# A change to a kernel

A Trainium2 kernel in Tile. Each change is traced through the code before it is run; then its result is given, and at the end why.

## The inputs

From the reference program:

~~~python
D_MODEL = 1024
BATCH = 1
SEQ = 1024
DEPTH = 2
GRID_W = 64
CTX_LEN = 256
N_MIXERS = 2
HEAD_DIM = 64
NORM_EPS = 1e-6
ATTN_SCALE = HEAD_DIM ** -0.5
A_HEADS = 16
A_KV_HEADS = 4
A_GROUP = A_HEADS // A_KV_HEADS
A_WIDTH = A_HEADS * HEAD_DIM
A_KV_WIDTH = A_KV_HEADS * HEAD_DIM
A_IN = 2 * A_WIDTH + 2 * A_KV_WIDTH
ROPE_THETA = 10000.0
ROPE_AXIS_DIM = HEAD_DIM // 2
ROPE_HALF = ROPE_AXIS_DIM // 2
Q_BLOCK = 128
B_HEADS = 16
B_WIDTH = B_HEADS * HEAD_DIM
B_IN = 4 * B_WIDTH
WIN_R = 8
WIN_C = 16
N_A_LAYERS = (DEPTH + N_MIXERS - 1) // N_MIXERS
N_B_LAYERS = DEPTH // N_MIXERS
kernel_name = "hybrid_gqa_natten_prefix_dit"
_drawn_inputs = setup_inputs
def setup_inputs(seed: int = 0) -> dict:
    key = jax.random.key(seed)
    ks = jax.random.split(key, 20)
    f32 = jnp.float32
    d = D_MODEL
    nrm = lambda k, shp, s: (jax.random.normal(k, shp, f32) * s)
    return {
        "x": nrm(ks[0], (BATCH, SEQ, d), 1.0),
        "c": nrm(ks[1], (BATCH, d), 1.0),
        "ctx": nrm(ks[2], (BATCH, CTX_LEN, d), 1.0),
        "c_ctx": nrm(ks[3], (d,), 1.0),
        "norm_g": 1.0 + nrm(ks[4], (DEPTH, d), 0.02),
        "w_mod": nrm(ks[5], (DEPTH, d, 3 * d), 0.5 * d ** -0.5),
        "b_mod": nrm(ks[6], (DEPTH, 3 * d), 0.01),
        "a_w_in": nrm(ks[7], (N_A_LAYERS, d, A_IN), d ** -0.5),
        "a_q_norm_g": 1.0 + nrm(ks[8], (N_A_LAYERS, HEAD_DIM), 0.02),
        "a_k_norm_g": 1.0 + nrm(ks[9], (N_A_LAYERS, HEAD_DIM), 0.02),
        "a_w_out": nrm(ks[10], (N_A_LAYERS, A_WIDTH, d), A_WIDTH ** -0.5),
        "b_w_in": nrm(ks[11], (N_B_LAYERS, d, B_IN), d ** -0.5),
        "b_rpb": nrm(ks[12], (N_B_LAYERS, B_HEADS, 2 * WIN_R - 1, 2 * WIN_C - 1), 0.02),
        "b_w_out": nrm(ks[13], (N_B_LAYERS, B_WIDTH, d), B_WIDTH ** -0.5),
        "final_norm_g": 1.0 + nrm(ks[14], (d,), 0.02),
    }
def setup_inputs(seed=0):
    import zlib
    import numpy as np
    out = dict(_drawn_inputs(seed))
    spreads = {}
    factors = {'ctx': 3.171,
     'norm_g': 8.0,
     'b_mod': 8.0,
     'a_q_norm_g': 8.0,
     'a_k_norm_g': 8.0,
     'b_rpb': 59.029,
     'final_norm_g': 8.337}
    for name, (base, spread) in spreads.items():
        noise = np.random.default_rng([zlib.crc32(name.encode()), seed]).standard_normal(out[name].shape)
        drawn = base * np.exp(spread * noise) if base else spread * noise
        out[name] = __import__('jax').numpy.asarray(drawn.astype(out[name].dtype))
    for name, factor in factors.items():
        out[name] = (out[name] * factor).astype(out[name].dtype)
    return out
~~~

## The kernel

This version passes the check below. Parts that the changes do not touch are left out, as marked.

~~~python
from contextlib import ExitStack
import numpy as np
import concourse.bass as bass
import concourse.tile as tile
from concourse import mybir
from concourse.masks import make_identity
from concourse._compat import with_exitstack
F32 = mybir.dt.float32
F16 = mybir.dt.float16
BF16 = mybir.dt.bfloat16
AF = mybir.ActivationFunctionType
ALU = mybir.AluOpType
AX = mybir.AxisListType
PSUM = bass.MemoryType.PSUM
DRAM = bass.MemoryType.DRAM
P = 128
D = 1024
KT = D // P
NX = 8
NC = 2
NT = NX + NC
TOK = NT * P
HD = 64
NH = 16
NKV = 4
EPS = 1e-6
WS = 32.0
# ... lines 28 to 33 stand in the diff
        it = min(live, key=lambda e: e[1] + e[2] * e[3])
        try:
            c = next(it[0])
            it[3] += c
            yield c
        except StopIteration:
            live.remove(it)
def once(f):
    f()
    yield 1.0
def run_all(g):
    for _ in g:
# ... lines 46 to 52 stand in the diff
    com = ctx.enter_context(tc.tile_pool(name="com", bufs=2))
    dram = ctx.enter_context(tc.tile_pool(name="dram", bufs=1, space=DRAM))
    psum = ctx.enter_context(tc.tile_pool(name="psum", bufs=2, space=PSUM))
    def ps_pj(name, dt=F32, shape=(P, 512)):
        return psum.tile(list(shape), dt, name=name, tag="pj", bufs=2)
    def ps_mx(name, dt=F32, shape=(P, 512)):
        return psum.tile(list(shape), dt, name=name, tag="mx", bufs=2)
    def ps_st(name):
        return psum.tile([P, 512], F32, name=name, tag="st", bufs=2)
    def ps_pv(name):
        return psum.tile([P, 4, 65], F32, name=name, tag="pv", bufs=2)
    start_order = ExitStack()
    start_order.enter_context(tc.manual_schedule(engines={mybir.EngineType.SP}))
    idf = main.tile([P, P], F32, name="idf")
    make_identity(nc, idf)
    id16 = main.tile([P, P], F16, name="id16")
# ... lines 69 to 72 left out
    S.dma_start(cct, cc)
    cth = main.tile([P, 2 * KT], F32, name="cth")
    S.activation(cth, cct, AF.Tanh, scale=0.5)
    s2 = main.tile([P, KT, 32], F32, name="s2")
    G.memset(s2, 0.0)
    V.scalar_tensor_tensor(s2[:, :, 0:2], cth.rearrange("p (a b) -> p a b", b=2), 1.0,
                           cct.rearrange("p (a b) -> p a b", b=2), op0=ALU.add, op1=ALU.mult)
    sel = main.tile([P, 2], F32, name="sel")
    S.dma_start(sel, sel_c)
    ng = main.tile([P, 2, KT], F32, name="ng")
    S.dma_start(ng, norm_g)
    bsc = main.tile([P, 2, 2, KT], F32, name="bsc")
    S.dma_start(bsc, b_cols)
    gb = main.tile([P, 2, KT], F32, name="gb")
    V.scalar_tensor_tensor(gb.rearrange("p a b -> p (a b)"), bsc[:, 1].rearrange("p a b -> p (a b)"), 1.0,
                           ng.rearrange("p a b -> p (a b)"), op0=ALU.add, op1=ALU.mult)
# ... lines 89 to 92 left out
    gate_d = dram.tile([2, 2, D], F32, name="gate_d")
    def mod_cols(l, kt, pool=None):
        if pool is not None:
# ... lines 96 to 102 left out
        else:
            tiles = []
            for j in range(KT // 2):
                st = com.tile([P, 2, 2, P], F32, name=f"wm{l}{kt}{j}", tag="stage", bufs=4)
# ... lines 107 to 110 left out
        ps = (ps_mx if l == 0 else ps_pj)(f"pm{l}{kt}", shape=(P, 2, P))
# ... lines 112 to 121 left out
    def mod_gates(l):
        ps = ps_pj(f"pmg{l}")
        for step in range(KT // 2):
            for j in range(4):
                kt, n = 2 * step + j // 2, j % 2
                st = com.tile([P, 512], F32, name=f"wg{l}{step}{j}", tag="stage", bufs=4)
# ... lines 128 to 139 left out
    def rstd_from(pool, ss, n, mul, add, tag):
        ms = pool.tile([P, 8], F32, name="ms_" + tag, tag="ms" + tag, bufs=2)
        V.tensor_scalar(ms[:, 0:n], ss, mul, add, op0=ALU.mult, op1=ALU.add)
        rs = pool.tile([P, 8], F32, name="rs_" + tag, tag="rs" + tag, bufs=2)
        G.tensor_tensor(rs[:, 0:n], ms[:, 0:n], mhalf[:, 0:n], op=ALU.pow)
        return rs
    def ln_tile(pool, xt, l, s, hi, lo, c0, nm):
        jk = pool.tile([P, D], BF16, name="xj" + nm, tag="xj", bufs=1)
        ss = pool.tile([P, 1], F32, name="lss" + nm, tag="lss", bufs=2)
        S.activation(jk, xt, AF.Square, accum_out=ss)
        rs = rstd_from(pool, ss, 1, 1.0 / D, EPS, "ln")
        V.tensor_scalar_mul(xt, xt, rs[:, 0:1])
        for hf in range(2):
# ... lines 153 to 166 left out
        st = com.tile([P, 512], F32, name="ws" + nm, tag="stage", bufs=4)
# ... lines 168 to 170 left out
        S.activation(h, st, AF.Copy, scale=WS)
        V.scalar_tensor_tensor(o, st, WS, h, op0=ALU.mult, op1=ALU.subtract)
# ... lines 173 to 175 left out
        for kt in range(KT):
# ... lines 177 to 193 left out
    k1 = ap.tile([P, NKV, TOK], F16, name="k1")
    k2 = ap.tile([P, NKV, TOK], F16, name="k2")
    v1 = ap.tile([P, NT, NKV, 129], F16, name="v1")
# ... lines 197 to 211 left out
        G.tensor_tensor(sq, qn, qn, op=ALU.mult)
        ss = pool.tile([P, 4], F32, name="qss" + nm, tag="qss", bufs=2)
        V.tensor_reduce(ss, sq, axis=AX.X, op=ALU.add)
        rs = rstd_from(pool, ss, n, 1.0 / HD, EPS * WS * WS, "q")
# ... lines 216 to 239 left out
    lp = lpool.enter_context(tc.tile_pool(name="lpool", bufs=1))
# ... lines 241 to 269 left out
        xt = xstage[t // 4][:, t % 4] if t < NX else lp.tile([P, D], F32, name=f"xt{t}", tag="xt", bufs=2)
        DM.dma_start(xt, x[t * P:(t + 1) * P, :] if t < NX else cx[(t - NX) * P:(t - NX + 1) * P, :])
        jk = lp.tile([P, D], BF16, name=f"xj{t}", tag="xj", bufs=1)
        ss = lp.tile([P, 1], F32, name=f"xss{t}", tag="lss", bufs=2)
        S.activation(jk, xt, AF.Square, accum_out=ss)
        rs = rstd_from(lp, ss, 1, 1.0 / D, EPS, "ln")
# ... lines 276 to 279 left out
        ps = ps_pj(f"pl{t0}{kt}", shape=(P, n, P))
# ... lines 281 to 292 left out
        vv = ps[:, 256:512].rearrange("p (h d) -> p h d", d=HD)
# ... lines 294 to 306 left out
        return psum.tile([P, 512], F32, name=f"pkv{t}", tag=tag, bufs=2)
# ... lines 308 to 311 left out
    for kt in range(KT):
# ... lines 313 to 330 left out
    for kt in range(KT):
# ... lines 332 to 335 left out
    hold = {}
# ... lines 337 to 346 left out
        for kt in range(KT):
# ... lines 348 to 356 left out
    aq = apool2.enter_context(tc.tile_pool(name="aq", bufs=2))
    NPAIR = NH // 2
# ... lines 359 to 362 left out
    def a_proj(u, at):
        q16s = {}
        def mm(b):
# ... lines 366 to 370 left out
                    aq.tile([P, n, 2, P], F16, name=f"{w}{u}{pt_}", tag=f"{w}{pt_}", bufs=2) for w in ("q1", "q2")
# ... lines 372 to 374 left out
            ps = ps_pj(f"pa{u}{b}", shape=(P, 2, 2, P))
# ... lines 376 to 392 left out
        def post(b):
            q1, q2 = pairs[(u, b // 2)][0:2]
# ... lines 395 to 399 left out
        def mgen(b):
            q1, _, _, mxs = pairs[(u, b // 2)]
            g = u // 2
            for i in range(2):
                if b < NX // 2:
                    for t in (2 * (b % 2), 2 * (b % 2) + 1):
                        for ch in range(2):
                            pm = ps_mx(f"pm{u}{b}{i}{t}{ch}")
# ... lines 408 to 411 left out
                pm = ps_mx(f"pmc{u}{b}{i}", shape=(P, 2, 256))
                t0 = 2 * (b % 2)
# ... lines 414 to 418 left out
        def rows(pt_):
            q2, mxs = pairs[(u, pt_)][1], pairs[(u, pt_)][3]
            n = PTN[pt_]
            for i in range(2):
                if pt_ < 2:
                    mx = aq.tile([P, 4], F32, name=f"mx{u}{pt_}{i}", tag="mxa", bufs=2)
                    V.tensor_reduce(mx, mxs[i], axis=AX.X, op=ALU.max)
                else:
                    mx = mxs[i][:, :, 2]
                nm16 = aq.tile([P, 4], F16, name=f"nm{u}{pt_}{i}", tag="nm", bufs=2)
                V.tensor_scalar(nm16[:, 0:n], mx[:, 0:n], -1.0, CSH, op0=ALU.mult, op1=ALU.add)
                put_rows(nm16, [q2[64:65, :, i, :]], n, f"{u}{pt_}{i}")
                yield 200
        items = []
        for b in range(NT // 2):
# ... lines 434 to 439 left out
            items.append((mm(b), v, v + w, 5120))
            items.append((post(b), vp, vp + 0.01, 220))
            items.append((mgen(b), vm, vm + mw, m))
            if b in (1, 3, 4):
                items.append((rows(b // 2), vm + mw + 0.01, vm + mw + 0.02, 400))
        return items
    def put_rows(nm16, dst, ntile, nm):
        for k, d in enumerate(dst):
            n = min(4, ntile - 4 * k)
            pr = ps_mx(f"pr{nm}{k}")
            for j in range(n):
                T.matmul(pr[64:65, j * P:(j + 1) * P], nm16[:, 4 * k + j:4 * k + j + 1], id16, start=True, stop=True)
            S.copy(d, pr[64:65, 0:n * P].rearrange("p (t q) -> p t q", q=P))
    def o_evict(pool, pv, og, n, sz, t0, i, nm):
        rs = pool.tile([P, 4], F32, name="ors" + nm, tag="ors", bufs=2)
        V.reciprocal(rs[:, 0:n], pv[:, 0:n, 64])
        for t in range(n):
            V.scalar_tensor_tensor(og[:, t, i * HD:(i + 1) * HD], pv[:, t, 0:HD], rs[:, t:t + 1],
                                   sz[:, t0 + t, i * HD:(i + 1) * HD], op0=ALU.mult, op1=ALU.mult)
    nsplit = [0]
    def p_split(hi, lo, p32, every=7):
        nsplit[0] += 1
        eng = V if nsplit[0] % every == 0 else G
        eng.tensor_tensor(lo, p32, hi, op=ALU.subtract)
    def pv_mm(pv, hi, lo, v, n, first, last):
        for t in range(n):
            c = slice(t * P, (t + 1) * P)
            T.matmul(pv[:, t, :], hi[:, c], v[:, 0:65], start=first and t == 0, stop=False)
            T.matmul(pv[:, t, 0:HD], hi[:, c], v[:, 65:129], start=False, stop=False)
            T.matmul(pv[:, t, :], lo[:, c], v[:, 0:65], start=False, stop=last and t == n - 1)
# ... lines 470 to 478 stand in the diff
                                       src[:, 0:n].rearrange("p t f -> p (t f)"))
            return
        po = psum.tile([P, 4, P], F32, name="po" + nm, tag="pv", bufs=2)
        for t in range(n):
            T.transpose(po[:, t, :], og[:, t, :], idf)
        pf = po[:, 0:n].rearrange("p t q -> p (t q)")
        S.copy(hi[:, u, c], pf)
        V.tensor_tensor(lo[:, u, c], pf, hi[:, u, c], op=ALU.subtract)
    og_t = {}
    def a_att(u, pt_):
        q1, q2, sz, _ = pairs[(u, pt_)]
        g = u // 2
        n = PTN[pt_]
        pend = []
        def flush(lag):
            while len(pend) > lag:
                pend.pop(0)()
        def p_tiles(st, nm):
            ph = aq.tile([P, 512], F16, name="ph" + nm, tag="ph", bufs=5)
            S.activation(ph, st, AF.Exp)
            p32 = aq.tile([P, 512], F32, name="pf" + nm, tag="pf", bufs=3)
            S.activation(p32, st, AF.Exp)
            pl = aq.tile([P, 512], F16, name="pl" + nm, tag="pl", bufs=5)
            p_split(ph, pl, p32, 6)
            return ph, pl
        og = aq.tile([P, 4, P], F32, name=f"og{u}{pt_}", tag="og", bufs=2)
        for i in range(2):
            pvs = ps_pv(f"pv{u}{i}{pt_}")
            if pt_ < 2:
                for kt in range(NT):
                    st = ps_st(f"st{u}{i}{pt_}{kt}")
                    kc = slice(kt * P, (kt + 1) * P)
                    so = st.rearrange("p (t q) -> p t q", q=P)
                    T.matmul(so, k1[:, g, kc], q1[:, :, i, :], start=True, stop=False)
                    T.matmul(so, k2[0:65, g, kc], q2[0:65, :, i, :], start=False, stop=True)
                    ph, pl = p_tiles(st, f"{u}{i}{pt_}{kt}")
                    pend.append(lambda pvs=pvs, ph=ph, pl=pl, kt=kt: pv_mm(
                        pvs, ph, pl, v1[:, kt, g, :], 4, kt == 0, kt == NT - 1))
                    flush(3)
                    yield 800
            else:
                st = ps_st(f"stc{u}{i}")
                for j in range(2):
                    kc = slice((NX + j) * P, (NX + j + 1) * P)
                    o = st[:, j * 256:(j + 1) * 256].rearrange("p (t q) -> p t q", q=P)
                    T.matmul(o, k1[:, g, kc], q1[:, :, i, :], start=True, stop=False)
                    T.matmul(o, k2[0:65, g, kc], q2[0:65, :, i, :], start=False, stop=True)
                ph, pl = p_tiles(st, f"c{u}{i}")
# ... lines 527 to 532 left out
            def fin(pvs=pvs, i=i):
                o_evict(aq, pvs, og, n, sz, 0, i, f"{u}{i}{pt_}")
                if i == 1:
                    if pt_ < 2:
                        o_out(aq, og, 4, o_hi, o_lo, u, pt_ * 512, f"{u}{pt_}")
                    else:
                        o_out(aq, og, 2, oc_hi, oc_lo, u, 0, f"{u}c")
# ... lines 540 to 546 left out
        for hf in range(2):
# ... lines 548 to 556 left out
    items = a_proj(0, -first)
# ... lines 558 to 567 left out
    for kt in range(KT):
        v = 2.1 + 0.5 * kt + (0.0 if kt % 2 == 0 else -0.1)
        items.append((once(lambda kt=kt: mod_cols(1, kt)), v, v + 0.01, 1))
# ... lines 571 to 578 left out
    def a_out(t, halves=(0, 1), tag="st"):
        op = ops["op"]
        s = 0 if t < NX else 1
        if gts.get("s") != s:
            gts["s"], gts["t"] = s, op.tile([P, D], F32, name=f"gt{t}", tag="gt", bufs=1)
            DM.dma_start(gts["t"], gate_d[0, s:s + 1, :].broadcast_to([P, D]))
        if t not in x1s:
            x1s[t] = op.tile([P, D], F32, name=f"x1{t}", tag="x1", bufs=4)
            DM.dma_start(x1s[t], x[t * P:(t + 1) * P, :] if t < NX else cx[(t - NX) * P:(t - NX + 1) * P, :])
        x1 = x1s[t]
        oh, ol = (o_hi, o_lo) if t < NX else (oc_hi, oc_lo)
        c = slice(t * P, (t + 1) * P) if t < NX else slice((t - NX) * P, (t - NX + 1) * P)
        for hf in halves:
            ps = psum.tile([P, 512], F32, name=f"poa{t}{hf}", tag=tag, bufs=2)
            hc = slice(hf * 512, (hf + 1) * 512)
            w = wout["a"][hf]
            n = 0
            for kt in range(KT):
                for a, b in ((0, 0), (0, 1), (1, 0)):
                    T.matmul(ps, (oh, ol)[a][:, kt, c], w[b][:, kt, :], start=n == 0, stop=n == 3 * KT - 1)
                    n += 1
                yield 640
            tm = op.tile([P, 512], F32, name=f"tm{t}{hf}", tag="tm", bufs=2)
            V.tensor_tensor(tm, ps, gts["t"][:, hc], op=ALU.mult)
            G.tensor_tensor(x1[:, hc], x1[:, hc], tm, op=ALU.add)
        if t < NX and halves[-1] == 1:
            DM.dma_start(x1_d[t * P:(t + 1) * P, :], x1)
    items.append((load_wout(a_w_out, "a"), 7.3, 7.47, 1600))
    items.append((once(open_out), 7.36, 7.37, 1))
    OV, OW = 7.4, 0.12
    for hf in range(2):
        for t in range(4):
            v = OV + OW * (4 * hf + t)
            items.append((a_out(t, (hf,), tag="pj"), v, v + OW, 5120))
    run_all(timeline(items))
    apool2.close()
    apool.close()
    bpool = ctx.enter_context(tc.tile_pool(name="bpool", bufs=1))
    hb_hi = bpool.tile([P, KT, TOK], F16, name="hb_hi")
    hb_lo = bpool.tile([P, KT, TOK], F16, name="hb_lo")
    tc.swap_default_side()
    lnpool = ExitStack()
    lnp = lnpool.enter_context(tc.tile_pool(name="lnpool", bufs=1))
    tc.swap_default_side()
    def b_ln(t):
        yield from ln_tile(lnp, x1s[t], 1, 0 if t < NX else 1, hb_hi, hb_lo, t * P, f"b{t}")
# ... lines 625 to 652 stand in the diff
        for kt in range(KT):
            def src(st, kt=kt):
                a = b_w_in[kt * P:(kt + 1) * P, u * P:u * P + 1]
                DM.dma_start(st.rearrange("p (r c) -> p r c", c=P),
                             bass.AP(a.tensor, a.offset, [[4 * D, P], [D, 4], [1, P]]))
            load_w(wb[u], src, kt, 1, 512, f"b{u}{kt}")
            yield 1.0
# ... lines 660 to 673 stand in the diff
            for kt in range(KT):
                for a, b in ((0, 0), (0, 1), (1, 0)):
                    T.matmul(ps[:, 0:n], wt[a][:, kt, which * P:(which + 1) * P], hb[b][:, kt, c0:c0 + n],
                             start=m == 0, stop=m == 3 * KT - 1)
                    m += 1
# ... lines 679 to 700 stand in the diff
                t = 2 * b + j
                m = 0
                for kt in range(KT):
                    for a, w in ((0, 0), (0, 1), (1, 0)):
                        if b < NX // 2:
                            T.matmul(ps[:, :, j, :], hb[a][:, kt, t * P:(t + 1) * P], wt[w][:, kt, 256:512],
                                     start=m == 0, stop=m == 3 * KT - 1)
                        else:
                            T.matmul(ps[:, 0, j, :], hb[a][:, kt, t * P:(t + 1) * P], wt[w][:, kt, 256:384],
                                     start=m == 0, stop=m == 3 * KT - 1)
                        m += 1
                        if m % 3 == 0:
                            yield 320
# ... lines 714 to 833 stand in the diff
            if step[0] == "l":
                yield from b_ln(t)
            else:
                for hf in ((0, 1) if len(step) == 2 else (int(step[2]),)):
                    run_all(a_out(t, (hf,), "pv" if (t + hf) % 2 else "st"))
                    yield 5120
    run_all(steps("l0 o8 l1 o9 l2 o4 l3 l8 o50 l9 o60 l4 o70"))
    items = [(steps("o51 o61 l5 o71 l6 l7"), 0, 0.8, 5120 * 3 + 450 * 6), (b_load(0), 0.05, 0.6, 8),
             (b_qk(0), 0.82, 1.8, 23040)]
    run_all(timeline(items))
    lnpool.close()
    opool.close()
    ypool.close()
    tc.swap_default_side()
# ... lines 848 to 875 stand in the diff
    fin_c = {}
    def b_out(t, tag):
        if not fin_c:
            fin_c["g1"] = bq.tile([P, D], F32, name="g1", tag="sz")
            DM.dma_start(fin_c["g1"], gate_d[1, 0:1, :].broadcast_to([P, D]))
            fin_c["fg"] = bq.tile([P, D], F32, name="fg", tag="q1")
# ... lines 882 to 889 stand in the diff
        for hf in range(2):
            ps = psum.tile([P, 512], F32, name=f"pob{t}{hf}", tag=tag, bufs=2)
            hc = slice(hf * 512, (hf + 1) * 512)
            n = 0
            for kt in range(KT):
                for a, b in ((0, 0), (0, 1), (1, 0)):
                    T.matmul(ps, (ob_hi, ob_lo)[a][:, kt, c], wout["b"][hf][b][:, kt, :], start=n == 0,
                             stop=n == 3 * KT - 1)
                    n += 1
# ... lines 899 to 911 stand in the diff
        items.append((b_out(t, "st"), 7.35 + 0.25 * t, 7.6 + 0.25 * t, 10240))
    run_all(timeline(items))
def _tables():
    idx = np.arange(GW * GR)
    col, row = idx // GR, idx % GR
    inv = (np.float32(10000.0) ** (-np.arange(0, 32, 2, dtype=np.float32) / np.float32(32))).astype(np.float32)
    ang = np.stack([row.astype(np.float32)[:, None] * inv, col.astype(np.float32)[:, None] * inv], 1)
    cos, sin = np.cos(ang), np.sin(ang)
    c64 = np.stack([cos, cos], 2).reshape(-1, HD)
    s64 = np.stack([sin, -sin], 2).reshape(-1, HD)
    lay = lambda a: np.ascontiguousarray(a.reshape(NX, P, HD).transpose(1, 0, 2)).astype(np.float32)
    p = np.arange(P)
    c_, r_ = p // GR, p % GR
    r0 = np.clip(r_ - 4, 0, 8)
    rowok = (r_[None, :] >= r0[:, None]) & (r_[None, :] < r0[:, None] + 8)
    lt = c_[None, :] < c_[:, None]
    q = np.zeros((P, 5, P), bool)
    q[:, 0] = rowok
    q[:, 1] = rowok & ~lt
# ... lines 931 to 952 stand in the diff
        "cx": i["ctx"][0],
        "cc": np.stack([i["c"][0], i["c_ctx"]], -1).reshape(KT, P, 2).transpose(1, 0, 2).reshape(P, 2 * KT),
        "norm_g": i["norm_g"].reshape(2, KT, P).transpose(2, 0, 1),
        "b_cols": i["b_mod"][:, 0:2 * D].reshape(2, 2, KT, P).transpose(3, 1, 0, 2),
        "sel_c": (np.arange(P)[:, None] % 32 == np.arange(2)[None, :]).astype(np.float32),
        "w_mod": i["w_mod"],
        "b_mod": i["b_mod"],
        "a_w_in": i["a_w_in"][0],
        "a_qg": i["a_q_norm_g"],
        "a_kg": i["a_k_norm_g"],
# ... lines 963 to 975 stand in the diff
    for name, a in arrs.items():
        a = np.ascontiguousarray(a)
        arrays[f"in_{name}"] = a
        args.append(nc.dram_tensor(f"in_{name}", a.shape, _mybir.dt.from_np(a.dtype), kind="ExternalInput").ap())
    args.append(nc.dram_tensor("out_0", (GR * GW, D), _mybir.dt.float32, kind="ExternalOutput").ap())
    with _tile.TileContext(nc, schedule_with_timeline_sim=True) as tc:
        trunk_kernel(tc, *args)
    r = _run(nc, [arrays], core_ids=[0])
    o = np.asarray(r.results[0]["out_0"])
    return np.ascontiguousarray(o.reshape(GW, GR, D).transpose(1, 0, 2)).reshape(1, GR * GW, D)
~~~

## The check

Each version is built for the chip and then run in the instruction-level simulator with its race detector on. The run must end, and the outputs must be finite and agree with the reference within bounds. A version can fail by a data race, a semaphore race, a deadlock, NaN or inf, wrong values, a read of memory that it has not written, or a refusal by the build. The simulator fills memory that was never written with NaN and refuses most reads of bytes that still belong to an earlier tile. Tile gives a tile its slot at its first write; tiles of one tag take their slots in the order in which the code first writes them, while other ready work may be reordered; a deadlock over slots is found when the kernel is built. The race detector takes semaphore waits and drains, with what follows from them, as order. Queue order serves between TensorE's matmuls and transposes, except in the row-tile case below; on another engine it does not order a compute instruction's write after an earlier compute instruction's read, whatever the distance. It also counts as data races, when nothing orders them, two engines on one PSUM bank and 32-partition quadrant, reads included; two matmuls from different row tiles of one tiling mode into one bank and quadrant; and two Pool instructions in which different Q7 cores both read or both write the same 16 partitions, the cores being counted from each operand's start partition. A wait on an engine's compute instruction covers its earlier compute instructions. Most reads of SBUF or PSUM bytes last written under another tensor's name are refused, padding included.

## Change 1, to the kernel above

~~~diff
--- before.py
+++ after.py
@@ -28,6 +28,8 @@
 CSH = 3.0
 NEG = -1.0e30
 GW, GR = 64, 16
+BEV, BLAG = 3, 2
+BP0, BP1 = -0.05, 0.92
 def timeline(items):
     live = [[g, float(a), (float(b) - a) / tot, 0.0] for g, a, b, tot in items]
     while live:
@@ -46,7 +48,7 @@
         pass
 @with_exitstack
 def trunk_kernel(ctx, tc, x, cx, cc, norm_g, b_cols, sel_c, w_mod, b_mod, a_w_in, a_qg, a_kg, a_w_out,
-                 b_w_in, rpb, rpbf, b_w_out, fin_g, cos_t, sin_t, mask_q, mask_k, out):
+                 b_w_in, rpb, b_w_out, fin_g, cos_t, sin_t, mask_q, out):
     nc = tc.nc
     V, S, G, T, DM = nc.vector, nc.scalar, nc.gpsimd, nc.tensor, nc.sync
     main = ctx.enter_context(tc.tile_pool(name="main", bufs=1))
@@ -470,9 +472,9 @@
     def o_out(pool, og, n, hi, lo, u, c0, nm):
         c = slice(c0, c0 + n * P)
         if u < NPAIR - 1:
-            oh = pool.tile([P, 4, P], F16, name="oh" + nm, tag="oh" if pool is aq else "ch", bufs=1 if pool is aq else 2)
+            oh = pool.tile([P, 4, P], F16, name="oh" + nm, tag="oh", bufs=1)
             S.copy(oh[:, 0:n], og[:, 0:n])
-            ol = pool.tile([P, 4, P], F16, name="ol" + nm, tag="ol" if pool is aq else "cl", bufs=1 if pool is aq else 2)
+            ol = pool.tile([P, 4, P], F16, name="ol" + nm, tag="ol", bufs=1)
             V.tensor_tensor(ol[:, 0:n], og[:, 0:n], oh[:, 0:n], op=ALU.subtract)
             for dst, src in ((hi, oh), (lo, ol)):
                 DM.dma_start_transpose(dst[:, u, c].rearrange("p (t q) -> p t q", q=P),
@@ -625,28 +627,24 @@
     bq = ctx.enter_context(tc.tile_pool(name="bq", bufs=2))
     ob_hi = main.tile([P, KT, NX * P], F16, name="ob_hi", tag="Y0")
     ob_lo = main.tile([P, KT, NX * P], F16, name="ob_lo", tag="Y1")
-    toe = []
-    for nm, src in (("q", rpb), ("k", rpbf)):
-        td = dram.tile([GR, NH, 31, GR], F32, name="toe" + nm)
-        with tc.issue_after(hold["dma"]):
-            for r in range(GR):
-                a = bass.AP(src.tensor, src.offset + 15 - r, [[31 * 31, NH], [31, 31], [1, GR]])
-                DM.dma_start(td[r], a)
-        toe.append(td)
+    toe = dram.tile([GR, NH, 31, GR], F32, name="toe")
+    with tc.issue_after(hold["dma"]):
+        for r in range(GR):
+            a = bass.AP(rpb.tensor, rpb.offset + 15 - r, [[31 * 31, NH], [31, 31], [1, GR]])
+            DM.dma_start(toe[r], a)
     bpairs = {}
     tabs = {}
     hb = (hb_hi, hb_lo)
-    def b_table(h, w):
-        td, mk_, nm = ((toe[0], mq, "q"), (toe[1], mk, "k"))[w]
-        tb = bl.tile([P, 5, P], F32, name=f"tb{nm}{h}", tag="tb" + nm, bufs=2)
-        tabs[(h, w)] = tb
+    def b_table(h):
+        tb = bl.tile([P, 5, P], F32, name=f"tb{h}", tag="tb", bufs=2)
+        tabs[h] = tb
         flat = tb[:, 1:4].rearrange("p a b -> p (a b)")
         for c in range(8):
             DM.dma_start(flat[c * GR:(c + 1) * GR, :],
-                         td[:, h].rearrange("r e k -> r (e k)")[:, (7 - c) * GR:(7 - c) * GR + 384])
-        G.tensor_tensor(tb[:, 0], tb[:, 1], mk_[:, 0], op=ALU.add)
-        G.tensor_tensor(tb[:, 4], tb[:, 3], mk_[:, 4], op=ALU.add)
-        G.tensor_tensor(tb[:, 1:4], tb[:, 1:4], mk_[:, 1:4], op=ALU.add)
+                         toe[:, h].rearrange("r e k -> r (e k)")[:, (7 - c) * GR:(7 - c) * GR + 384])
+        G.tensor_tensor(tb[:, 0], tb[:, 1], mq[:, 0], op=ALU.add)
+        G.tensor_tensor(tb[:, 4], tb[:, 3], mq[:, 4], op=ALU.add)
+        G.tensor_tensor(tb[:, 1:4], tb[:, 1:4], mq[:, 1:4], op=ALU.add)
     wb = {}
     def b_load(u):
         wb[u] = x_pair(u % 2, f"wb{u}")
@@ -660,14 +658,11 @@
     def b_qk(u):
         wt = wb[u]
         q1 = bq.tile([P, 2, NX * P], F16, name=f"bq1{u}", tag="q1")
-        q2 = bq.tile([P, 2, NX * P], F16, name=f"bq2{u}", tag="q2")
         k1_ = bq.tile([P, 2, TOK], F16, name=f"bk1{u}", tag="k1")
-        k2_ = bq.tile([P, 2, TOK], F16, name=f"bk2{u}", tag="k2")
-        v1_ = bq.tile([P, NT, 2, 129], F16, name=f"bv1{u}", tag="v1")
+        k2_ = bq.tile([P, TOK], F16, name=f"bk2{u}", tag="k2")
+        v1_ = bq.tile([P, NT, 2, P], F16, name=f"bv1{u}", tag="v1")
         sz = bq.tile([P, NX, P], F32, name=f"bsz{u}", tag="sz")
-        bpairs[u] = (q1, q2, k1_, k2_, v1_, sz)
-        G.memset(k2_[64:65], 1.0)
-        G.memset(v1_[:, :, :, 64:65], 2.0 * WS * WS)
+        bpairs[u] = (q1, k1_, k2_, v1_, sz)
         for which, c0, n in ((0, 0, 512), (1, 0, 512), (1, 1024, 256), (0, 512, 512), (1, 512, 512)):
             ps = ps_pj(f"pb{u}{which}{c0}")
             m = 0
@@ -679,22 +674,21 @@
                     if m % 3 == 0:
                         yield 640 * n / 512
             for i in range(2):
-                src = ps[i * 64:(i + 1) * 64, 0:n]
+                own, oth = slice(i * 64, i * 64 + 64), slice(64 - i * 64, 128 - i * 64)
+                src = ps[own, 0:n]
                 cs = slice(c0, c0 + n)
                 if which == 0:
                     sc = HD ** -0.5 / WS
-                    S.activation(q1[0:64, i, cs], src, AF.Copy, scale=sc)
-                    V.scalar_tensor_tensor(q1[64:128, i, cs], src, sc, q1[0:64, i, cs], op0=ALU.mult,
+                    S.activation(q1[own, i, cs], src, AF.Copy, scale=sc)
+                    V.scalar_tensor_tensor(q1[oth, i, cs], src, sc, q1[own, i, cs], op0=ALU.mult, op1=ALU.subtract)
+                else:
+                    S.activation(k1_[own, i, cs], src, AF.Copy, scale=1.0 / WS)
+                    V.scalar_tensor_tensor(k2_[own, cs], src, 1.0 / WS, k1_[own, i, cs], op0=ALU.mult,
                                            op1=ALU.subtract)
-                    V.tensor_copy(q2[0:64, i, cs], q1[0:64, i, cs])
-                else:
-                    S.activation(k1_[0:64, i, cs], src, AF.Copy, scale=1.0 / WS)
-                    V.scalar_tensor_tensor(k2_[0:64, i, cs], src, 1.0 / WS, k1_[0:64, i, cs], op0=ALU.mult,
-                                           op1=ALU.subtract)
-                    V.tensor_copy(k1_[64:128, i, cs], k1_[0:64, i, cs])
+                    V.tensor_copy(k1_[oth, i, cs], k1_[own, i, cs])
     def b_vz(u):
         wt = wb[u]
-        v1_, sz = bpairs[u][4:6]
+        v1_, sz = bpairs[u][3:5]
         for b in range(NT // 2):
             ps = ps_pj(f"pvz{u}{b}", shape=(P, 2, 2, P))
             for j in range(2):
@@ -714,120 +708,102 @@
             for j in range(2):
                 vv = ps[:, 0, j].rearrange("p (h d) -> p h d", d=HD)
                 S.copy(v1_[:, 2 * b + j, :, 0:HD], vv)
-                V.tensor_tensor(v1_[:, 2 * b + j, :, 65:129], vv, v1_[:, 2 * b + j, :, 0:HD], op=ALU.subtract)
+                V.tensor_tensor(v1_[:, 2 * b + j, :, HD:P], vv, v1_[:, 2 * b + j, :, 0:HD], op=ALU.subtract)
             if b < NX // 2:
                 th = bq.tile([P, 2 * P], F32, name=f"bth{u}{b}", tag="th", bufs=1)
                 zf = ps[:, 1].rearrange("p t f -> p (t f)")
                 S.activation(th, zf, AF.Tanh, scale=0.5 / WS)
                 V.scalar_tensor_tensor(sz[:, 2 * b:2 * b + 2].rearrange("p t f -> p (t f)"), th, 1.0, zf,
                                        op0=ALU.add, op1=ALU.mult)
-    def b_max(u, i):
-        q1, q2, k1_, k2_, v1_, sz = bpairs[u]
-        tq = tabs[(2 * u + i, 0)]
-        mn = bl.tile([P, NX], F32, name=f"bmn{u}{i}", tag="bmn", bufs=2)
-        mc = bl.tile([P, NX], F32, name=f"bmc{u}{i}", tag="bmc", bufs=2)
-        for t in range(NX):
-            lo_, hi_ = max(0, t - 1), min(NX, t + 2)
-            n = hi_ - lo_
-            pm = ps_mx(f"bpm{u}{i}{t}", shape=(P, 4, P))
-            T.matmul(pm[:, 0:n].rearrange("p a b -> p (a b)"), q1[0:64, i, t * P:(t + 1) * P],
-                     k1_[0:64, i, lo_ * P:hi_ * P], start=True, stop=True)
-            tsel = tq[:, 2:5:2] if t == 0 else (tq[:, 0:3:2] if t == NX - 1 else tq[:, 1:4])
-            jk = bl.tile([P, 3, P], BF16, name=f"jk{u}{i}{t}", tag="jk", bufs=1)
-            V.tensor_tensor_reduce(jk[:, 0:n], pm[:, 0:n], tsel, op0=ALU.add, op1=ALU.max, scale=1.0,
-                                   scalar=-3.0e38, accum_out=mn[:, t:t + 1])
-            yield 170
-            if t % 2:
-                pm = ps_mx(f"bpc{u}{i}{t}", shape=(P, 2, 256))
-                for j in range(2):
-                    T.matmul(pm[:, j, :], q1[0:64, i, (t - 1 + j) * P:(t + j) * P], k1_[0:64, i, NX * P:TOK],
-                             start=True, stop=True)
-                V.tensor_reduce(mc[:, t - 1:t + 1], pm, axis=AX.X, op=ALU.max)
-                yield 220
-        V.tensor_tensor(mn, mn, mc, op=ALU.max)
-        nm16 = bl.tile([P, NX], F16, name=f"bnm{u}{i}", tag="bnm", bufs=2)
-        V.tensor_scalar(nm16, mn, -1.0, CSH, op0=ALU.mult, op1=ALU.add)
-        put_rows(nm16, [q2[64:65, i, c * 512:(c + 1) * 512].rearrange("p (t q) -> p t q", q=P) for c in range(2)], NX,
-                 f"b{u}{i}")
-        yield 300
-    def b_att(u, i, halves=(0, 1)):
-        q1, q2, k1_, k2_, v1_, sz = bpairs[u]
-        tk = tabs[(2 * u + i, 1)]
+    def b_att(u):
+        q1, k1_, k2_, v1_, sz = bpairs[u]
         pend = []
         def flush(lag):
             while len(pend) > lag:
                 pend.pop(0)()
-        def s_block(kt, qc, n, nm):
-            st = ps_st(nm)
-            kc = slice(kt * P, (kt + 1) * P)
-            T.matmul(st[:, 0:n], k1_[:, i, kc], q1[:, i, qc], start=True, stop=False)
-            T.matmul(st[:, 0:n], k2_[0:65, i, kc], q2[0:65, i, qc], start=False, stop=True)
-            return st
-        pn = {}
-        for hf in halves:
-            pvs = ps_pv(f"bpv{u}{i}{hf}")
-            if i == 0:
-                og_t[hf] = bl.tile([P, 4, P], F32, name=f"bog{u}{hf}", tag=f"og{hf}", bufs=1)
-            og = og_t[hf]
-            for j in range(2):
-                st = s_block(NX + j, slice(hf * 512, (hf + 1) * 512), 512, f"bsc{u}{i}{hf}{j}")
-                nm = f"{u}{i}{hf}{j}"
-                ch = bl.tile([P, 512], F16, name="bch" + nm, tag="ch", bufs=2)
-                S.activation(ch, st, AF.Exp)
-                cf = bl.tile([P, 512], F32, name="bcf" + nm, tag="cf", bufs=2)
-                S.activation(cf, st, AF.Exp)
-                cl = bl.tile([P, 512], F16, name="bcl" + nm, tag="cl", bufs=2)
-                p_split(ch, cl, cf)
-                pend.append(lambda pvs=pvs, ch=ch, cl=cl, j=j: pv_mm(
-                    pvs, ch, cl, v1_[:, NX + j, i, :], 4, j == 0, False))
-                flush(2)
-                yield 850
-            if len(halves) == 2:
-                blocks = [(kt, 0, NX) for kt in (range(0, 5) if hf == 0 else range(5, 8))]
-            else:
-                blocks = [(kt, 4 * hf, 4 * hf + 4) for kt in (range(0, 5) if hf == 0 else range(3, 8))]
-            for kt, q_lo, q_hi in blocks:
-                lo_, hi_ = max(q_lo, kt - 1), min(q_hi, kt + 2)
-                m = hi_ - lo_
-                n = m * P
-                st = s_block(kt, slice(lo_ * P, hi_ * P), n, f"bsn{u}{i}{hf}{kt}")
-                nm = f"{u}{i}{hf}{kt}"
-                pb = bl.tile([P, 3, P], F32, name="bpn" + nm, tag="pn", bufs=2)
-                sv = st[:, 0:n].rearrange("p (a b) -> p a b", b=P)
-                ix = [0 if (kt, t) == (1, 0) else 4 if (kt, t) == (6, 7) else 2 + t - kt for t in range(lo_, hi_)]
-                if ix[-1] - ix[0] == m - 1:
-                    V.tensor_tensor(pb[:, 0:m], sv, tk[:, ix[0]:ix[-1] + 1], op=ALU.add)
-                else:
-                    V.tensor_tensor(pb[:, 0:3:2], sv[:, 0:3:2], tk[:, ix[0]:ix[2] + 1:ix[2] - ix[0]], op=ALU.add)
-                    V.tensor_tensor(pb[:, 1], sv[:, 1], tk[:, 2], op=ALU.add)
-                ph = bl.tile([P, 3, P], F16, name="bph" + nm, tag="pnh", bufs=5)
-                S.activation(ph[:, 0:m], pb[:, 0:m], AF.Exp)
-                S.activation(pb[:, 0:m], pb[:, 0:m], AF.Exp)
-                pl = bl.tile([P, 3, P], F16, name="bpl" + nm, tag="pnl", bufs=5)
-                p_split(ph[:, 0:m], pl[:, 0:m], pb[:, 0:m])
-                for t in range(lo_, hi_):
-                    pn[(kt, t)] = (ph[:, t - lo_], pl[:, t - lo_])
-                yield 320
-            def fin(pvs=pvs, og=og, hf=hf):
-                todo = [(kt, t) for kt in range(NX) for t in range(hf * 4, hf * 4 + 4) if abs(kt - t) <= 1]
-                for x_, (kt, t) in enumerate(todo):
-                    ph, pl = pn[(kt, t)]
-                    o, v = pvs[:, t % 4, :], v1_[:, kt, i, :]
-                    T.matmul(o, ph, v[:, 0:65], start=False, stop=False)
-                    T.matmul(o[:, 0:HD], ph, v[:, 65:129], start=False, stop=False)
-                    T.matmul(o, pl, v[:, 0:65], start=False, stop=x_ == len(todo) - 1)
-                o_evict(bl, pvs, og, 4, sz, hf * 4, i, f"b{u}{i}{hf}")
-                if i == 1:
-                    o_out(bl, og, 4, ob_hi, ob_lo, u, hf * 512, f"b{u}{hf}")
-            pend.append(fin)
+        def scores(o, i, t, kc):
+            rows = slice(i * 64, i * 64 + 64)
+            qc = slice(t * P, (t + 1) * P)
+            T.matmul(o, q1[:, i, qc], k1_[:, i, kc], start=True, stop=False)
+            T.matmul(o, q1[rows, i, qc], k2_[rows, kc], start=False, stop=True)
+        for hf in range(2):
+            og = bl.tile([P, 4, P], F32, name=f"bog{u}{hf}", tag="og", bufs=2)
+            for i in range(2):
+                tq = tabs[2 * u + i]
+                pv = psum.tile([P, 4, P], F32, name=f"bpv{u}{i}{hf}", tag="pv", bufs=2)
+                sums = bl.tile([P, 4, 2], F32, name=f"bsm{u}{i}{hf}", tag="sums", bufs=2)
+                for t0 in (hf * 4, hf * 4 + 2):
+                    nm = f"{u}{i}{t0}"
+                    near = {t: range(max(0, t - 1), min(NX, t + 2)) for t in (t0, t0 + 1)}
+                    off = {t0: 0, t0 + 1: len(near[t0]) + 2}
+                    nb = sum(len(r) for r in near.values()) + 4
+                    pf = bl.tile([P, 10, P], F32, name="bpf" + nm, tag="pf", bufs=2)
+                    mx = bl.tile([P, 2, 2], F32, name="bmx" + nm, tag="bmx", bufs=3)
+                    for t in (t0, t0 + 1):
+                        n = len(near[t])
+                        st = ps_st(f"bsn{u}{i}{t}")
+                        scores(st[:, 0:n * P], i, t, slice(near[t][0] * P, (near[t][-1] + 1) * P))
+                        tsel = tq[:, 2:5:2] if t == 0 else (tq[:, 0:3:2] if t == NX - 1 else tq[:, 1:4])
+                        V.tensor_tensor_reduce(pf[:, off[t]:off[t] + n],
+                                               st[:, 0:n * P].rearrange("p (a b) -> p a b", b=P), tsel, op0=ALU.add,
+                                               op1=ALU.max, scale=1.0, scalar=-3.0e38, accum_out=mx[:, t - t0, 0:1])
+                        yield 320
+                    sx = ps_mx(f"bsc{nm}", shape=(P, 2, 256))
+                    for j in range(2):
+                        scores(sx[:, j, :], i, t0 + j, slice(NX * P, TOK))
+                    V.tensor_reduce(mx[:, :, 1], sx, axis=AX.X, op=ALU.max)
+                    nmx = bl.tile([P, 2], F32, name="bnx" + nm, tag="bnx", bufs=3)
+                    V.tensor_reduce(nmx, mx, axis=AX.X, op=ALU.max)
+                    V.tensor_scalar(nmx, nmx, -1.0, CSH, op0=ALU.mult, op1=ALU.add)
+                    ph = bl.tile([P, 10, P], F16, name="bph" + nm, tag="ph", bufs=2)
+                    pl = bl.tile([P, 10, P], F16, name="bpl" + nm, tag="pl", bufs=2)
+                    for t in (t0, t0 + 1):
+                        a, j = off[t], t - t0
+                        b_ = a + len(near[t])
+                        m = nmx[:, j:j + 1]
+                        cx_ = sx[:, j, :].rearrange("p (a b) -> p a b", b=P)
+                        S.activation(ph[:, a:b_], pf[:, a:b_], AF.Exp, bias=m)
+                        S.activation(ph[:, b_:b_ + 2], cx_, AF.Exp, bias=m)
+                        S.activation(pf[:, a:b_], pf[:, a:b_], AF.Exp, bias=m, accum_out=sums[:, t % 4, 0:1])
+                        S.activation(pf[:, b_:b_ + 2], cx_, AF.Exp, bias=m, accum_out=sums[:, t % 4, 1:2])
+                        p_split(ph[:, a:b_ + 2], pl[:, a:b_ + 2], pf[:, a:b_ + 2], BEV)
+                    pht = bl.tile([P, 10, P], F16, name="bpht" + nm, tag="pht", bufs=3)
+                    plt = bl.tile([P, 10, P], F16, name="bplt" + nm, tag="plt", bufs=3)
+                    for dst, src in ((pht, ph), (plt, pl)):
+                        DM.dma_start_transpose(dst[:, 0:nb], src[:, 0:nb].rearrange("p a b -> p (a b)"))
+                    def pvs(pv=pv, pht=pht, plt=plt, i=i, t0=t0, near=near, off=off):
+                        for t in (t0, t0 + 1):
+                            keys = list(near[t]) + [NX, NX + 1]
+                            for x_, kt in enumerate(keys):
+                                T.matmul(pv[:, t % 4, :], pht[:, off[t] + x_], v1_[:, kt, i, :],
+                                         start=t % 4 == 0 and x_ == 0, stop=False)
+                                T.matmul(pv[:, t % 4, 0:HD], plt[:, off[t] + x_], v1_[:, kt, i, 0:HD], start=False,
+                                         stop=t % 4 == 3 and x_ == len(keys) - 1)
+                    pend.append(pvs)
+                    flush(BLAG)
+                    yield 1250
+                def fin(pv=pv, sums=sums, og=og, i=i, hf=hf):
+                    nm = f"{u}{i}{hf}"
+                    sm = bl.tile([P, 4], F32, name="bse" + nm, tag="bse", bufs=2)
+                    V.tensor_reduce(sm, sums, axis=AX.X, op=ALU.add)
+                    V.tensor_scalar_mul(sm, sm, 2.0 * WS * WS)
+                    V.reciprocal(sm, sm)
+                    oc = bl.tile([P, 4, HD], F32, name="boc" + nm, tag="boc", bufs=2)
+                    S.copy(oc, pv[:, :, HD:P])
+                    V.tensor_tensor(oc, pv[:, :, 0:HD], oc, op=ALU.add)
+                    for t in range(4):
+                        V.scalar_tensor_tensor(og[:, t, i * HD:(i + 1) * HD], oc[:, t], sm[:, t:t + 1],
+                                               sz[:, hf * 4 + t, i * HD:(i + 1) * HD], op0=ALU.mult, op1=ALU.mult)
+                    if i == 1:
+                        o_out(bl, og, 4, ob_hi, ob_lo, u, hf * 512, f"b{u}{hf}")
+                pend.append(fin)
+                if u == NPAIR - 1 and i == 1:
+                    flush(0)
         flush(0)
-        yield 2000
-    C_QK, C_VZ, C_BM = 40 * 640 - 8 * 320, 8 * 10 * 320 * 3 // 3, 8 * 170 + 4 * 220 + 300
+        yield 500
+    C_BP, C_BA = 23040 + 25600, 8 * 1890 + 500
     def b_proj(u):
-        return timeline([(b_qk(u), 0, 0.47, 23040), (b_vz(u), 0.47, 1, 25600),
-                         (b_max(u, 0), 0.53, 0.76, C_BM), (b_max(u, 1), 0.76, 0.99, C_BM)])
-    C_BP = 23040 + 25600 + 2 * C_BM
-    C_BA = 4 * 850 + 8 * 320 + 2000
+        return timeline([(b_qk(u), 0, 0.47, 23040), (b_vz(u), 0.47, 1, 25600)])
     def steps(txt):
         for step in txt.split():
             t = int(step[1])
@@ -848,28 +824,17 @@
     bl = ctx.enter_context(tc.tile_pool(name="bl", bufs=1))
     tc.swap_default_side()
     mq = bl.tile([P, 5, P], BF16, name="mq")
-    mk = bl.tile([P, 5, P], BF16, name="mk")
     DM.dma_start(mq, mask_q)
-    DM.dma_start(mk, mask_k)
     for h in range(2):
-        b_table(h, 0)
-    run_all(timeline([(b_vz(0), 0, 1, 25600), (b_load(1), 0, 0.5, 8), (b_max(0, 0), 0.1, 0.55, C_BM),
-                      (b_max(0, 1), 0.55, 1, C_BM),
-                      (once(lambda: b_table(0, 1)), 0.8, 0.9, 1), (once(lambda: b_table(1, 1)), 0.85, 0.9, 1)]))
+        b_table(h)
+    run_all(timeline([(b_vz(0), 0, 1, 25600), (b_load(1), 0, 0.5, 8)]))
     items = []
     for u in range(NPAIR):
-        if u < NPAIR - 1:
-            items.append((b_att(u, 0), u, u + 0.5, C_BA))
-            items.append((b_att(u, 1), u + 0.5, u + 1, C_BA))
-        else:
-            for x_, (hf, i) in enumerate(((0, 0), (0, 1), (1, 0), (1, 1))):
-                items.append((b_att(u, i, (hf,)), u + 0.25 * x_, u + 0.25 * x_ + 0.25, C_BA / 2))
+        items.append((b_att(u), u, u + 1, C_BA))
         if u + 1 < NPAIR:
-            items.append((b_proj(u + 1), u - (0.08 if u else 0), u + 0.92, C_BP))
+            items.append((b_proj(u + 1), u + BP0, u + BP1, C_BP))
             for i in range(2):
-                h = 2 * (u + 1) + i
-                items.append((once(lambda h=h: b_table(h, 0)), u + 0.05 + 0.03 * i, u + 1, 1))
-                items.append((once(lambda h=h: b_table(h, 1)), u + (0.55, 1.01)[i], u + 2, 1))
+                items.append((once(lambda h=2 * (u + 1) + i: b_table(h)), u + (0.76, 1.01)[i], u + 2, 1))
         if u + 2 < NPAIR:
             items.append((b_load(u + 2), u + 0.02, u + 0.45, 8))
     items.append((load_wout(b_w_out, "b"), 6.9, 7.2, 1600))
@@ -882,8 +847,8 @@
             DM.dma_start(fin_c["fg"], fin_g.broadcast_to([P, D]))
         g1, fg = fin_c["g1"], fin_c["fg"]
         if t == 0 or t > 3:
-            fin_c["t"] = [bq.tile([P, D], F32, name=f"{w}{t}", tag=w) for w in ("k1", "k2", "v1")]
-        xt, x2, ot = fin_c["t"]
+            fin_c["t"] = [bq.tile([P, D], F32, name=f"{w}{t}", tag=w) for w in ("k1", "v1")]
+        xt, x2 = fin_c["t"]
         DM.dma_start(xt, x1_d[t * P:(t + 1) * P, :])
         sss = [bl.tile([P, 1], F32, name=f"fss{t}{hf}", tag=f"fss{hf}", bufs=2) for hf in range(2)]
         c = slice(t * P, (t + 1) * P)
@@ -899,13 +864,13 @@
                 yield 640
             V.tensor_tensor(x2[:, hc], ps, g1[:, hc], op=ALU.mult)
             (V if t == NX - 1 else G).tensor_tensor(x2[:, hc], x2[:, hc], xt[:, hc], op=ALU.add)
-            S.activation(ot[:, hc], x2[:, hc], AF.Square, accum_out=sss[hf])
+            S.activation(xt[:, hc], x2[:, hc], AF.Square, accum_out=sss[hf])
         V.tensor_tensor(sss[0], sss[0], sss[1], op=ALU.add)
         rs = rstd_from(bl, sss[0], 1, 1.0 / D, EPS, "fin")
         for hf in range(2):
             hc = slice(hf * 512, (hf + 1) * 512)
-            V.scalar_tensor_tensor(ot[:, hc], x2[:, hc], rs[:, 0:1], fg[:, hc], op0=ALU.mult, op1=ALU.mult)
-            DM.dma_start(out[t * P:(t + 1) * P, hc], ot[:, hc])
+            V.scalar_tensor_tensor(x2[:, hc], x2[:, hc], rs[:, 0:1], fg[:, hc], op0=ALU.mult, op1=ALU.mult)
+            DM.dma_start(out[t * P:(t + 1) * P, hc], x2[:, hc])
     for t in range(4):
         items.append((b_out(t, "pj"), 7.35 + 0.25 * t, 7.6 + 0.25 * t, 10240))
     for t in range(4, NX):
@@ -931,22 +896,16 @@
     q[:, 2] = rowok
     q[:, 3] = rowok & lt
     q[:, 4] = rowok
-    k = np.zeros((P, 5, P), bool)
-    k[:, 0] = rowok.T
-    k[:, 1] = (rowok & lt).T
-    k[:, 2] = rowok.T
-    k[:, 3] = (rowok & ~lt).T
-    k[:, 4] = rowok.T
     import ml_dtypes
     m = lambda b: np.where(b, 0.0, NEG).astype(ml_dtypes.bfloat16)
-    return lay(c64), lay(s64), m(q), m(k)
+    return lay(c64), lay(s64), m(q)
 def kernel(**inputs):
     import concourse.bacc as _bacc
     import concourse.tile as _tile
     from concourse import mybir as _mybir
     from concourse.bass_utils import run_bass_kernel_spmd as _run
     i = {k: np.asarray(v) for k, v in inputs.items()}
-    cos_t, sin_t, mask_q, mask_k = _tables()
+    cos_t, sin_t, mask_q = _tables()
     rp = np.pad(i["b_rpb"][0].transpose(0, 2, 1), ((0, 0), (0, 0), (8, 8)))
     arrs = {
         "x": i["x"][0].reshape(GR, GW, D).transpose(1, 0, 2).reshape(GR * GW, D),
@@ -963,13 +922,11 @@
         "a_w_out": i["a_w_out"][0],
         "b_w_in": i["b_w_in"][0],
         "rpb": rp,
-        "rpbf": rp[:, ::-1, ::-1],
         "b_w_out": i["b_w_out"][0],
         "fin_g": i["final_norm_g"][None, :],
         "cos_t": cos_t,
         "sin_t": sin_t,
         "mask_q": mask_q,
-        "mask_k": mask_k,
     }
     nc = _bacc.Bacc("TRN2", target_bir_lowering=False, num_devices=1)
     arrays, args = {}, []
~~~

### Trace

1. Hunks in order.
- Constants `BEV, BLAG = 3, 2`, `BP0, BP1`; `rpbf`, `mask_k` dropped.
- `o_out`: tags `oh`/`ol`, bufs 1, in both layers.
- One DRAM table `toe`; `b_table(h)` on tag `tb`, bufs 2.
- `b_qk`: `q2` removed, `k2_` is [P, TOK], `v1_` is 128 wide, memsets removed; hi/lo halves placed by `own`/`oth`.
- `b_vz`: lo of v goes to columns 64:128.
- `b_max` removed; `b_att(u)` rewritten: query-major scores in `st` and `mx` banks, `pf`/`ph`/`pl`, DMA transposes into `pht`/`plt` (bufs 3), `pv` [P,4,128], `sums`.
- Schedule: tables at `u + 0.76` and `u + 1.01`.
- `b_out`: `ot` removed, `xt` takes the Square output, `x2` is scaled in place.
- Host tables trimmed.

2. `b_qk` layout. For i=0, own=0:64, oth=64:128: q1 = [hi; lo], k1_ = [hi; hi], k2_[0:64] = k lo. For i=1, own=64:128, oth=0:64: q1 = [lo; hi], k1_ = [hi; hi], k2_[64:128] = k lo. The first matmul of `scores` gives (hi+lo)·khi over 128 rows. The second uses `rows = slice(i*64, i*64+64)` = own, giving qhi·klo, both operands starting at one partition. The chunk list covers q columns 0:1024 and k columns 0:1280, so every byte read is written. Each `scalar_tensor_tensor` has one PSUM and one SBUF input, which is legal.

3. Row tiles. The 64-row matmuls run at row 0 (i=0) and row 64 (i=1). Can two of them land in one bank unordered? The Trainium skill, PSUM — Partial Sum Buffer, warns that different row tiles cannot share a bank at once. Within one tile only one 64-row position occurs; its partner is the full 128-row mode. When `st` passes from an i=0 tile to an i=1 tile, the slot is released only after `V.tensor_tensor_reduce` has read it, and that read waited on TensorE. For `sx` the release follows the `S.activation` reads. A semaphore chain separates the two positions.

4. Written-bits. `sx[:, 0]` runs start/accumulate, then `sx[:, 1]` starts: the bank's bits clear, but group 0 is finished and its data stay. `pv` is 4×128×4 = 2048 B, one bank. Only t%4=0, x_=0 has `start`. For t%4=1..3 the first `pht` matmul covers all 128 columns with clear bits and overwrites; the `plt` matmul then adds onto 0:64. `pend` is popped in order, so pvs(t0) precedes pvs(t0+2) and `fin`.

5. Indices. t0=0: near {0:[0,1], 1:[0,1,2]}, off {0, 4}, nb=9; blocks 0:2, 2:4, 4:7, 7:9. t0=2: off {0, 5}, nb=10. t0=6: near {6:[5,6,7], 7:[6,7]}, off {0, 5}, nb=9; last block 7:9. The transposes read `0:nb`, all written by the activations and `p_split`. `keys` follows the same order, near then NX, NX+1. `tsel` gives slices 2,4 for t=0 and 0,2 for t=7, two blocks each, matching n=2. `mx[:, :, 0]` and `mx[:, :, 1]` are both written before `nmx`; all 8 entries of `sums` are written over the two t0 trips before `fin`.

6. Values. p = exp(s − max + 3) ≤ e³ ≈ 20, inside fp16. Masked entries are −1e30 in fp32 `pf` and give 0. The in-place Exp on `pf` follows the `ph` read, a tracked dependency. v carries a factor WS=32 and `sz` carries 2·WS, so `2.0 * WS * WS` on the sums equals the removed ones-column value. `oc` = pv[0:64] + pv[64:128] = ph·vhi + pl·vhi + ph·vlo. The denominator is at least about e³·2048, finite.

7. Lag against slots. Name the pv groups G0..G3 = (hf0,i0), (hf0,i1), (hf1,i0), (hf1,i1), with blocks A,B,fin0,C,D,fin1,E,F,fin2,G,H,fin3. With `flush(2)` after each block: after B nothing pops; after C, A and B pop; after D, fin0; after E, C and D; after F, fin1; after G, E and F; after H, fin2.
- `pht` bufs 3: D takes A's slot, A was issued after C. E takes B's, F takes C's, both issued earlier. Fits.
- `pv` bufs 2: G2 is first written at pvs(E), after fin0. `og` bufs 2: one per hf, first written in fin.
- `sums` bufs 2: G2's first write is in block E, after fin0 (popped after D). G3's first write is in G, after fin1 (popped after F). Exactly enough.
- For u=7 `o_out` takes `po` on tag `pv`. `flush(0)` at i=1 runs fin1 before G2 opens; G0's slot is free after fin0, so `po` has room. For hf=1, fin2 precedes fin3 likewise.

8. Timeline. Yields per t0: 320+320+1250 = 1890, times 8, plus 500 = 15620 = `C_BA`. `b_att(u)` ends near u + 15120/15620 = u+0.968, before `b_att(u+1)` starts. Table 2(u+1) is issued at u+0.76 and needs the slot of table 2u, last read in (hf1,i0). That block's trips start at 4×1890/15620 = 0.484 and its last `tsel` read is issued at (5×1890+320)/15620 = 0.625. Earlier than 0.76. Table 2u+3 comes at u+1.01, after table 2u+1's last read, and `tabs[2u+3]` is looked up at about u+1.24. `tabs[2u+2]` exists at u+1.

9. `b_proj(u+1)` starts at u−0.05, bufs 2 in `bq`. It needs the `q1`/`k1`/`k2` slots of pair u−1. The first write comes after 8 yields of 640: 5120/23040×0.47 of the span ≈ 0.1, so near u+0.05, when all score matmuls of u−1 are issued. `v1`/`sz` are first written near u+0.45. For u=0, `bpairs[0]` exists from the earlier `b_qk(0)`. The lines of `x_pair` are left out; `b_load` timing is unchanged.

10. Transposes. All are issued from `DM` (sync), one stream, fp16, SBUF destination. The Trainium skill, DMA: Bandwidth & Descriptors, forbids two different streams at once. Shapes are 128×1152 or 128×1280 into block offsets of 256 B; the builder's size limit for this call is not printed.

11. `b_out`. For t=0..3 `xt` and `x2` are reused. The reload of `xt` waits on the Square write, and the new `x2` write waits on the output DMA, both tracked on the same tile. Square overwrites `xt[:, hc]` only after the add of that half. `k1`, `v1` at t=0 take pair 6's freed slot; at t=4 they take pair 7's slot, t=4 starting at 8.35, after `b_att(7)`. `g1` and `fg` take the spare `sz` and `q1` slots. Items 0..3 read `ob_hi` columns of hf=0: t=0 starts at 7.35, but the kt=7 read comes at about 7.35 + 7×640/10240×0.25 = 7.46. fin1 of u=7 is issued in the step beginning after D's yield, at 7 + 4×1890/15620 = 7.484. The kt=7 step is picked once 7 yields have passed: 7.35 + 4480/10240×0.25 = 7.459 < 7.484. So the matmul reading `ob_hi[:, 7, 0:128]` is traced before `o_out` writes it. In the passing order, (hf0,i1) spanned 7.25–7.5 with `C_BA/2` = 3980 and yields 2×850+5×320 = 3300, so `fin` ran at 7.25 + 0.25×3300/3980 = 7.457 < 7.459. The old margin of 0.002 is lost.

12. Check of the new time. D's `yield 1250` brings the count to 7560; the next step runs `pend.append(fin)` and `flush(0)` at key 7.484. `b_out(0)` at 7.459 is the smaller key and goes first. `ob_hi[:, 7]` and `ob_lo[:, 7]` are written only by `o_out` for u=7, so these bytes still hold the earlier `Y0`/`Y1` tiles.

13. Forecast. Slots, banks and values close. The read in step 11 precedes its write in trace order on every schedule, so nothing makes it wait for the data. The run should be refused for reading another tile's bytes; space in `bl` could not be totalled.

Verdict before the run: it reads memory that it has not written, or goes out of bounds (chance of passing: 6 in 100).

### Result

The version read memory that it had not written, or went out of bounds.

~~~text
RuntimeError: Attempt to read data for sbuf tensor ob_hi_14117 (id: 2055) accessed memory that's potentially conflicting with
  - oa_hi_1207 (line 356, id: 226)
~~~

## Trying a fix

Steps 11 and 12 found it: the message's `ob_hi_14117` is the tile that `b_out(0)` reads at `kt` 7, and `oa_hi_1207` is the earlier tile whose bytes, likely tag `Y0`, still lie there. The repair must bring that read behind key 7.484.

~~~diff
--- before.py
+++ after.py
@@ -873,7 +873,7 @@
             DM.dma_start(out[t * P:(t + 1) * P, hc], x2[:, hc])
     for t in range(4):
-        items.append((b_out(t, "pj"), 7.35 + 0.25 * t, 7.6 + 0.25 * t, 10240))
+        items.append((b_out(t, "pj"), 7.4 + 0.25 * t, 7.65 + 0.25 * t, 10240))
     for t in range(4, NX):
-        items.append((b_out(t, "st"), 7.35 + 0.25 * t, 7.6 + 0.25 * t, 10240))
+        items.append((b_out(t, "st"), 7.4 + 0.25 * t, 7.65 + 0.25 * t, 10240))
     run_all(timeline(items))
 def _tables():
~~~

The `kt` 7 step of `b_out(0)` moves to 7.4 + 4480/10240 × 0.25 = 7.509, behind `fin` and `o_out` at 7.484, so the matmul waits for the copies. Items 4 to 7 start at 8.4 or later, after `b_att(7)` ends. Both groups move alike, so their mutual order and slot use stay, and no space is added. The remaining risk is a race or wrong values in the new attention that the refusal hid. Chance of passing: 85 in 100.

The patched version passed the check.

The run confirms that moving all eight `b_out` items later by 0.05 ends the refusal; the build, the race detector and the values pass too, though no chip ran it. The patch cures the fault, since the read now waits for `o_out`. It gives up 0.05 of the interleaving with `b_att(7)`. The shift of items 4 to 7 was not tested apart, and the link to tag `Y0` rests on left-out lines.

## Why change 1 failed

The deciding rule is in the code: `timeline` steps the item with the smallest key `e[1] + e[2] * e[3]`, and a read traced before its write gets no dependency on it. Before the change the separate (hf0, i1) item protected the same `b_out` line, by 0.002 in the key. By the code, a chip would also multiply stale bytes in place of pair 7's output (not run).

The trace in hindsight. Step 11 decided it and step 12 confirmed the order. One number in step 9 is false: `v1_` and `sz` are first written after the 23040 of `b_qk` and the 16 yields of 320 of the first `b_vz` block, at u − 0.05 + 0.97×28160/48640 ≈ u+0.51, not near u+0.45. The later time leaves its slot argument standing. Step 9 left `x_pair` unseen; step 10 left the transpose size limit open; step 13 could not total `bl`. The patched version differs only in the start and end keys of the eight `b_out` items, so its pass settles space, the transpose sizes and the slot counts of steps 7 to 9 for the build and the simulator. The trace named no second fault, and the run showed none.

To carry over. When a change regroups or retimes a producer in a `timeline`-interleaved trace, recompute the key at which it writes each shared tile and compare it with the key at which every consumer item reads that tile, also where the consumer's own lines are unchanged.
